# Mixer phase rescheduled: skip products moved from Pool to the Vector engine, convolution and SiLU slots set by tables, PE order of high and low weight matmuls alternated by chunk parity

A Trainium2 kernel in raw Bass, reviewed for correctness before it was run.

## The reference

~~~python
import math
import jax, jax.numpy as jnp
from jax import lax
import numpy as np
D_MODEL = 2048
BATCH = 1
SEQ = 256
DEPTH = 2
D_MIX = D_MODEL
ATTN_WIDTH = D_MIX // 2
ATTN_HEAD_DIM = 128
ATTN_HEADS = ATTN_WIDTH // ATTN_HEAD_DIM
ROPE_DIM = ATTN_HEAD_DIM // 4
ROPE_THETA = 500000.0
MOBA_BLOCK = 256
MOBA_TOPK = 3
Q_CHUNK = 16
SSD_WIDTH = D_MIX - ATTN_WIDTH
SSD_HEAD_DIM = 64
SSD_HEADS = SSD_WIDTH // SSD_HEAD_DIM
SSD_GROUPS = 2
SSD_STATE = 128
SSD_CONV = 4
SSD_CHUNK = 128
CONV_DIM = SSD_WIDTH + 2 * SSD_GROUPS * SSD_STATE
IN_DIM = 3 * ATTN_WIDTH + SSD_WIDTH + CONV_DIM + SSD_HEADS
D_FF = 4 * D_MODEL
NORM_EPS = 1e-6
kernel_name = "hymba_moba_ssd_sandwich_trunk"
def rms_norm(x, gain):
    xf = x.astype(jnp.float32)
    inv = lax.rsqrt(jnp.mean(xf * xf, axis=-1, keepdims=True) + NORM_EPS)
    return (xf * inv).astype(x.dtype) * gain
def partial_rope(t, positions):
    half = ROPE_DIM // 2
    inv_freq = ROPE_THETA ** (-jnp.arange(half, dtype=jnp.float32) / half)
    ang = positions.astype(jnp.float32)[:, None, :, None] * inv_freq
    cos, sin = jnp.cos(ang), jnp.sin(ang)
    x1 = t[..., :half]
    x2 = t[..., half:ROPE_DIM]
    rot = jnp.concatenate([x1 * cos - x2 * sin, x2 * cos + x1 * sin], axis=-1).astype(t.dtype)
    return jnp.concatenate([rot, t[..., ROPE_DIM:]], axis=-1)
def moba_attention(q, k, v, positions):
    B_, H, S, Dh = q.shape
    n_blocks = -(-S // MOBA_BLOCK)
    pad = n_blocks * MOBA_BLOCK - S
    q = partial_rope(q, positions) * (Dh ** -0.5)
    k = partial_rope(k, positions)
    kb = jnp.pad(k, ((0, 0), (0, 0), (0, pad), (0, 0))).reshape(B_, H, n_blocks, MOBA_BLOCK, Dh)
    vb = jnp.pad(v, ((0, 0), (0, 0), (0, pad), (0, 0))).reshape(B_, H, n_blocks, MOBA_BLOCK, Dh)
    k_mean = jnp.mean(kb.astype(jnp.float32), axis=3)
    gate = jnp.einsum('bhsd,bhnd->bhsn', q.astype(jnp.float32), k_mean)
    q_block = jnp.arange(S) // MOBA_BLOCK
    past = jnp.arange(n_blocks)[None, :] < q_block[:, None]
    gate = jnp.where(past, gate, -jnp.inf)
    k_sel = min(MOBA_TOPK, n_blocks)
    _, idx = lax.top_k(gate, k_sel)
    valid = idx < q_block[None, None, :, None]
    n_chunks = S // Q_CHUNK
    q_c = q.reshape(B_, H, n_chunks, Q_CHUNK, Dh).transpose(2, 0, 1, 3, 4)
    idx_c = idx.reshape(B_, H, n_chunks, Q_CHUNK, k_sel).transpose(2, 0, 1, 3, 4)
    val_c = valid.reshape(B_, H, n_chunks, Q_CHUNK, k_sel).transpose(2, 0, 1, 3, 4)
    starts = jnp.arange(n_chunks, dtype=jnp.int32) * Q_CHUNK
    b_ix = jnp.arange(B_)[:, None, None, None]
    h_ix = jnp.arange(H)[None, :, None, None]
    key_off = jnp.arange(MOBA_BLOCK)
    def attend_chunk(args):
        qc, ic, vc, start = args
        own = start // MOBA_BLOCK
        k_g = kb[b_ix, h_ix, ic]
        v_g = vb[b_ix, h_ix, ic]
        k_own = lax.dynamic_index_in_dim(kb, own, axis=2, keepdims=False)
        v_own = lax.dynamic_index_in_dim(vb, own, axis=2, keepdims=False)
        s_sel = jnp.einsum('bhqd,bhqjkd->bhqjk', qc, k_g).astype(jnp.float32)
        s_sel = jnp.where(vc[..., None], s_sel, -jnp.inf).reshape(B_, H, Q_CHUNK, k_sel * MOBA_BLOCK)
        s_own = jnp.einsum('bhqd,bhkd->bhqk', qc, k_own).astype(jnp.float32)
        q_pos = start + jnp.arange(Q_CHUNK)
        k_pos = own * MOBA_BLOCK + key_off
        s_own = jnp.where(k_pos[None, :] <= q_pos[:, None], s_own, -jnp.inf)
        p = jax.nn.softmax(jnp.concatenate([s_sel, s_own], axis=-1), axis=-1).astype(v.dtype)
        p_sel = p[..., :k_sel * MOBA_BLOCK].reshape(B_, H, Q_CHUNK, k_sel, MOBA_BLOCK)
        p_own = p[..., k_sel * MOBA_BLOCK:]
        return (jnp.einsum('bhqjk,bhqjkd->bhqd', p_sel, v_g)
                + jnp.einsum('bhqk,bhkd->bhqd', p_own, v_own))
    out = lax.map(attend_chunk, (q_c, idx_c, val_c, starts))
    return out.transpose(1, 2, 0, 3, 4).reshape(B_, H, S, Dh)
def causal_depthwise_conv(x, w, b):
    K, C = w.shape
    out = lax.conv_general_dilated(x, w[:, None, :], window_strides=(1,), padding=[(K - 1, 0)],
                                   dimension_numbers=('NWC', 'WIO', 'NWC'), feature_group_count=C)
    return out + b
def segsum(x):
    T = x.shape[-1]
    xr = jnp.broadcast_to(x[..., :, None], x.shape + (T,))
    xr = jnp.where(jnp.tril(jnp.ones((T, T), dtype=bool), -1), xr, 0.0)
    cs = jnp.cumsum(xr, axis=-2)
    return jnp.where(jnp.tril(jnp.ones((T, T), dtype=bool)), cs, -jnp.inf)
def ssd_scan(x, a_dt, Bm, Cm):
    B_, S, H, P = x.shape
    G, N = Bm.shape[2], Bm.shape[3]
    E = H // G
    L = SSD_CHUNK
    nc = S // L
    xc = x.reshape(B_, nc, L, G, E, P)
    Bc = Bm.reshape(B_, nc, L, G, N)
    Cc = Cm.reshape(B_, nc, L, G, N)
    a = a_dt.reshape(B_, nc, L, G, E).transpose(0, 3, 4, 1, 2)
    a_cs = jnp.cumsum(a, axis=-1)
    decay_in = jnp.exp(segsum(a)).astype(x.dtype)
    cb = jnp.einsum('bclgn,bcsgn->bcgls', Cc, Bc)
    y_diag = jnp.einsum('bcgls,bgecls,bcsgep->bclgep', cb, decay_in, xc)
    decay_to_end = jnp.exp(a_cs[..., -1:] - a_cs).astype(x.dtype)
    chunk_states = jnp.einsum('bclgn,bgecl,bclgep->bcgepn', Bc, decay_to_end, xc)
    chunk_decay = jnp.exp(a_cs[..., -1]).astype(x.dtype)
    def step(state, inp):
        dec, new = inp
        return state * dec[..., None, None] + new, state
    init = jnp.zeros((B_, G, E, P, N), x.dtype)
    _, prev = lax.scan(step, init, (chunk_decay.transpose(3, 0, 1, 2),
                                    chunk_states.transpose(1, 0, 2, 3, 4, 5)))
    prev = prev.transpose(1, 0, 2, 3, 4, 5)
    y_off = jnp.einsum('bclgn,bcgepn,bgecl->bclgep', Cc, prev, jnp.exp(a_cs).astype(x.dtype))
    return (y_diag + y_off).reshape(B_, S, H, P)
def hybrid_mixer(h, positions, w_in, conv_w, conv_b, dt_bias, a_log, d_skip,
                 attn_out_norm, ssd_out_norm, w_out):
    B_, S, _ = h.shape
    proj = h @ w_in
    o1 = ATTN_WIDTH
    o2 = 2 * ATTN_WIDTH
    o3 = 3 * ATTN_WIDTH
    o4 = o3 + SSD_WIDTH
    o5 = o4 + CONV_DIM
    q, k, v, z, xbc, dt = jnp.split(proj, [o1, o2, o3, o4, o5], axis=-1)
    def heads(t):
        return t.reshape(B_, S, ATTN_HEADS, ATTN_HEAD_DIM).transpose(0, 2, 1, 3)
    attn = moba_attention(heads(q), heads(k), heads(v), positions)
    attn = attn.transpose(0, 2, 1, 3).reshape(B_, S, ATTN_WIDTH)
    attn = rms_norm(attn, attn_out_norm)
    xbc = jax.nn.silu(causal_depthwise_conv(xbc, conv_w, conv_b))
    xs, Bm, Cm = jnp.split(xbc, [SSD_WIDTH, SSD_WIDTH + SSD_GROUPS * SSD_STATE], axis=-1)
    dt = jax.nn.softplus(dt.astype(jnp.float32) + dt_bias.astype(jnp.float32))
    a = -jnp.exp(a_log.astype(jnp.float32))
    xh = xs.reshape(B_, S, SSD_HEADS, SSD_HEAD_DIM)
    y = ssd_scan(xh * dt[..., None].astype(xh.dtype), dt * a,
                 Bm.reshape(B_, S, SSD_GROUPS, SSD_STATE), Cm.reshape(B_, S, SSD_GROUPS, SSD_STATE))
    y = y + d_skip[:, None] * xh
    y = y.reshape(B_, S, SSD_WIDTH) * jax.nn.silu(z)
    y = rms_norm(y.reshape(B_, S, SSD_GROUPS, SSD_WIDTH // SSD_GROUPS),
                 ssd_out_norm.reshape(SSD_GROUPS, SSD_WIDTH // SSD_GROUPS)).reshape(B_, S, SSD_WIDTH)
    mix = jnp.concatenate([attn, y], axis=-1)
    return mix @ w_out
def setup_inputs(seed: int = 0) -> dict:
    key = jax.random.key(seed)
    ks = jax.random.split(key, 18)
    f32 = jnp.float32
    def normal(k, shape, scale):
        return jax.random.normal(k, shape, f32) * scale
    def gain(k, shape):
        return 1.0 + 0.05 * jax.random.normal(k, shape, f32)
    x = jax.random.normal(ks[0], (BATCH, SEQ, D_MODEL), f32)
    offset = jax.random.randint(ks[1], (BATCH, 1), 0, 4096, dtype=jnp.int32)
    positions = offset + jnp.arange(SEQ, dtype=jnp.int32)[None, :]
    dt_init = jnp.exp(jax.random.uniform(ks[9], (DEPTH, SSD_HEADS), f32,
                                         math.log(1e-3), math.log(1e-1)))
    dt_bias = dt_init + jnp.log(-jnp.expm1(-dt_init))
    a_log = jnp.log(jax.random.uniform(ks[10], (DEPTH, SSD_HEADS), f32, 1.0, 16.0))
    return {
        "x": x,
        "positions": positions,
        "pre_mix_norm": gain(ks[2], (DEPTH, D_MODEL)),
        "post_mix_norm": gain(ks[3], (DEPTH, D_MODEL)),
        "pre_mlp_norm": gain(ks[4], (DEPTH, D_MODEL)),
        "post_mlp_norm": gain(ks[5], (DEPTH, D_MODEL)),
        "w_in": normal(ks[6], (DEPTH, D_MODEL, IN_DIM), D_MODEL ** -0.5),
        "conv_w": normal(ks[7], (DEPTH, SSD_CONV, CONV_DIM), SSD_CONV ** -0.5),
        "conv_b": normal(ks[8], (DEPTH, CONV_DIM), 0.01),
        "dt_bias": dt_bias,
        "a_log": a_log,
        "d_skip": gain(ks[11], (DEPTH, SSD_HEADS)),
        "attn_out_norm": gain(ks[12], (DEPTH, ATTN_WIDTH)),
        "ssd_out_norm": gain(ks[13], (DEPTH, SSD_WIDTH)),
        "w_out": normal(ks[14], (DEPTH, D_MIX, D_MODEL), D_MIX ** -0.5),
        "w_up": normal(ks[15], (DEPTH, D_MODEL, D_FF), D_MODEL ** -0.5),
        "w_down": normal(ks[16], (DEPTH, D_FF, D_MODEL), D_FF ** -0.5),
    }
def reference(x, positions, pre_mix_norm, post_mix_norm, pre_mlp_norm, post_mlp_norm,
              w_in, conv_w, conv_b, dt_bias, a_log, d_skip, attn_out_norm, ssd_out_norm,
              w_out, w_up, w_down):
    for l in range(DEPTH):
        h = rms_norm(x, pre_mix_norm[l])
        h = hybrid_mixer(h, positions, w_in[l], conv_w[l], conv_b[l], dt_bias[l], a_log[l],
                         d_skip[l], attn_out_norm[l], ssd_out_norm[l], w_out[l])
        x = x + rms_norm(h, post_mix_norm[l])
        h = rms_norm(x, pre_mlp_norm[l])
        h = jnp.square(jax.nn.relu(h @ w_up[l])) @ w_down[l]
        x = x + rms_norm(h, post_mlp_norm[l])
    return x
_drawn_inputs = setup_inputs
def setup_inputs(seed=0):
    import zlib
    import numpy as np
    out = dict(_drawn_inputs(seed))
    spreads = {}
    factors = {'conv_b': 6.096}
    for name, (base, spread) in spreads.items():
        noise = np.random.default_rng([zlib.crc32(name.encode()), seed]).standard_normal(out[name].shape)
        drawn = base * np.exp(spread * noise) if base else spread * noise
        out[name] = __import__('jax').numpy.asarray(drawn.astype(out[name].dtype))
    for name, factor in factors.items():
        out[name] = (out[name] * factor).astype(out[name].dtype)
    return out
~~~

## The kernel before

This version passed the check below.

Parts that the change does not touch are left out, as marked.

~~~python
from contextlib import ExitStack
import itertools
import numpy as np
import concourse.bass as bass
from concourse import mybir
ALU = mybir.AluOpType
ACT = mybir.ActivationFunctionType
AX = mybir.AxisListType
F32 = mybir.dt.float32
F32R = mybir.dt.float32r
I32 = mybir.dt.int32
BF16 = mybir.dt.bfloat16
P = 128
DEPTH, D, SEQ, DFF = 2, 2048, 256, 8192
TT = SEQ // P
KT = D // P
HEADS, DH, ROPE, THETA = 8, 128, 32, 500000.0
HALF = ROPE // 2
AW = HEADS * DH
SH, SP_, SG, SN, TAPS = 16, 64, 2, 128, 4
SW = SH * SP_
CONV = SW + 2 * SG * SN
EPS = 1e-6
NEG = -3e38
RING = 4
CK = 2
CB = 512
NC = KT // CK
W = CK * CB
WARM = 12
AHEAD = 3
B_XBC, B_Q, B_K, B_V, B_Z, B_OUT, B_MLP = 0, 3, 5, 7, 9, 11, 15
QUARTERS = 4
QB = DFF // QUARTERS // CB
NB = B_MLP + QUARTERS * 2 * QB
MIX_SLOTS = B_MLP * NC
COL_Q, COL_K, COL_V, COL_Z, COL_XBC = 0, AW, 2 * AW, 3 * AW, 3 * AW + SW
COL_DT = COL_XBC + CONV
NCT = CONV // P
G_MIX, G_MLP, G_ATTN, G_SSD = 0, KT, 2 * KT, 2 * KT + AW // P
G_TAP = G_SSD + SW // P
G_BIAS = G_TAP + TAPS * NCT
NPRM = G_BIAS + NCT
PE_DT, PE_DT_TURN, PE_DECAY, PE_XTOK, PE_CB, PE_STATE = 7, 10, 17, 20, 28, 31
PE_SEG = [34 + 2 * i for i in range(8)]
PE_YD = [36 + 2 * i for i in range(8)]
PE_YOFF = [46, 50]
PE_SCORE = [59 + 5 * p for p in range(4)]
PE_PT = [s + 3 for s in PE_SCORE]
PE_PV = [s + 6 for s in PE_SCORE]
PE_ATTNT = [84, 85, 86, 87]
PE_SSDT = [83, 85, 90, 91]
AD_DIAG, AD_DTT, AD_DT, AD_DECAY, AD_XTOK, AD_XDT, AD_CB, AD_STATE = 8, 11, 14, 21, 24, 30, 32, 35
AD_SEG = [38 + 2 * i for i in range(8)]
AD_Y = [42 + 4 * j for j in range(4)]
AD_ROPE = [37, 39, 45, 47, 53, 55, 60, 62]
AD_SOFT = [s + 4 for s in PE_SCORE]
AD_PT = [s + 7 for s in PE_SCORE]
AD_O = [s + 10 for s in PE_SCORE]
AD_ATTN_NORM = 85
AD_ATTNT = [88, 89, 90, 91]
AD_SSDT = [87, 89, 94, 95]
ATTNT_BANK, SSDT_BANK = [0, 1, 3, 0], [2, 2, 2, 3]
X_SUM, X_MS, X_INV, X_EPS, Y_SUM, Y_MS, Y_INV, A_MS, A_INV, S0_MS, S0_INV, S1_MS, S1_INV = range(13)
NST = 13
DT_IN, DT_ABS, DT_EXP, DT_TMP, DT_S, DT_S2, DT, A_DT = range(8)
SQ_X0, SQ_S0, SQ_A, SQ_S1, SQ_Y0, SQ_X1 = 8, 10, 12, 14, 22, 30
SQ_Y1 = SQ_X1 + TT * QB
DVE_LINKS = 38
NORM_PE = {0: (2, 3), 1: (4,), 2: (5,), 3: (6,), 4: (7,)}
NORM_BEFORE = {AHEAD: (0, 1), AHEAD + 1: (2, 3)}
NORM_BEHIND = {AHEAD + 2: (4,), AHEAD + 3: (5,), AHEAD + 4: (6,), AHEAD + 5: (7,)}
def is_first(q, i):
    return type(q) is int and type(i) is int and q == 0 and i == 0
def leaves(b):
    return NC * (b + 1) + AHEAD - 1
def trunk(nc, x, positions, pre_mix_norm, post_mix_norm, pre_mlp_norm, post_mlp_norm, w_in, conv_w,
          conv_b, dt_bias, a_log, d_skip, attn_out_norm, ssd_out_norm, w_out, w_up, w_down, out):
    ctx = ExitStack()
    with ctx:
        def sb(name, shape, dt=F32):
            return ctx.enter_context(nc.sbuf_tensor(name, shape, dt))
        raw = sb("raw", [P, RING, W])
        w_hi = sb("w_hi", [P, RING, W], F32R)
        w_lo = sb("w_lo", [P, RING, W], F32R)
        x_sb = sb("x_sb", [P, TT, D])
        a_both = sb("a_both", [P, KT, 2, SEQ], F32R)
        u_hi = sb("u_hi", [P, KT, SEQ], F32R)
        u_lo = sb("u_lo", [P, KT, SEQ], F32R)
        ybuf = sb("ybuf", [P, TT * D])
        xbcT = sb("xbcT", [P, NCT, SEQ])
        x_tok = sb("x_tok", [P, TT, SW])
        v_tok = sb("v_tok", [P, TT, AW])
        zg = sb("zg", [P, D])
        b_tok = sb("b_tok", [P, SG, SN])
        convr = sb("convr", [P, 2, 2, TAPS - 1 + SEQ])
        wk = sb("wk", [P, 4, CB])
        cbm = sb("cbm", [P, TT * SG, P])
        wdt_both = sb("wdt_both", [P, 2 * KT * SH + P - 2 * SH], F32R)
        ident = sb("ident", [P, P])
        tri = sb("tri", [P, P])
# ... lines 102 to 125 left out
        wide = [ctx.enter_context(nc.psum_tensor(f"wide{i}", [P, 4, CB], F32)) for i in range(2)]
        acc = [[wide[0][:, 2 * i + j] for j in range(2)] for i in range(2)]
        M = [wide[1][:, i] for i in range(4)]
# ... lines 129 to 183 left out
        sem = {n: ctx.enter_context(nc.semaphore(n)) for n in per}
        raw_landed = [ctx.enter_context(nc.semaphore(f"raw_landed{s}")) for s in range(RING)]
        acc_free = [ctx.enter_context(nc.semaphore(f"acc_free{i}")) for i in range(2)]
# ... lines 187 to 189 left out
        x_landed = [ctx.enter_context(nc.semaphore(f"x_landed{c}")) for c in range(4)]
        once = {n: ctx.enter_context(nc.semaphore(n)) for n in names}
        def upto(name, l, n):
            return sem[name], l * per[name] + n
        def chunk(b, c):
            return b * NC + c
        def half_through(l, b, k):
# ... lines 197 to 216 left out
        def pair(i):
            return wide[0][:, 2 * i:2 * i + 2]
        def heads8(a, t, g):
            return a[:, t, g * CB:(g + 1) * CB].rearrange("p (h n) -> p h n", h=SH // SG)
        def per_head(a, g):
            n = SH // SG
            return a[:, g * n:(g + 1) * n].unsqueeze(2).broadcast_to([P, n, SP_])
# ... lines 224 to 234 left out
        def _(sp):
            def load(b, c, src):
                sp.wait_ge(sem["split_done"], chunk(b, c) + 1)
                sp.dma_start(raw[:, c % RING].rearrange("p (k n) -> p k n", k=CK),
                             src.rearrange("(k p) n -> p k n", p=P)).then_inc(raw_landed[c % RING], 16)
            def load_halves(b, w, l, c0):
                for c in range(NC):
                    k, c4 = divmod(c, NC // 2)
                    sp.wait_ge(sem["split_done"], chunk(b, c) + 1)
                    sp.dma_start(raw[:, c % RING].rearrange("p (k n) -> p k n", k=2 * CK),
                                 w[l, c4 * 2 * CK * P:(c4 + 1) * 2 * CK * P, bass.ds(c0 + k * SEQ, SEQ)]
# ... lines 246 to 277 left out
        def _(pool):
# ... lines 279 to 319 left out
            pool.tensor_copy(cmask[:], cmask_w).then_inc(ready, 1)
            pool.tensor_copy(wdt_both[:, 2 * KT * SH:], wdt_w).then_inc(ready, 1)
            pool.wait_ge(once["table_sin"], 2)
            pool.tensor_tensor(tab_turn, tab_sin, tab_sin, ALU.mult).then_inc(step, 1)
            pool.wait_ge(step, 8)
            pool.tensor_scalar(cosT[:], tab_turn, -2.0, 1.0, ALU.mult, ALU.add).then_inc(once["table_ready"], 1)
            pool.memset(row_all[:, DEPTH], 0.0).then_inc(once["row_ready"], 1)
            pool.wait_ge(once["row_landed"], 16 * 3)
            pool.tensor_copy(row[:], row_all[:, 0]).then_inc(once["row_ready"], 1)
            pool.wait_ge(once["row_ready"], 2)
            with pool.Fori(0, DEPTH) as l:
                def power(name, n, k_out, k_in, waited, w_n):
                    pool.wait_ge(*upto(waited, l, w_n))
                    return pool.tensor_tensor(st[:, k_out], st[:, k_in], minus_half[:], ALU.pow)
                pool.wait_ge(sem["mm_done"], RING + chunk(l * NB, 0))
                pool.dma_start(wdt, w_in[bass.ds(l, 1), :, COL_DT:COL_DT + SH]
                               .rearrange("a (k p) n -> p (a k) n", p=P)).then_inc(sem["wdt_landed"], 16)
                power("x_inv", 1, X_INV, X_MS, "x_ms", 1).then_inc(sem["x_inv"], 1)
                pool.wait_ge(*upto("xtok_ready", l, 4))
                for i in range(TT * SG):
                    t, g = divmod(i, SG)
                    pool.tensor_tensor(heads8(ys, t, g), heads8(x_tok, t, g), per_head(row[:, 2], g),
                                       ALU.mult).then_inc(sem["skip_done"], 1)
                def seg_weights(i):
                    t, g, hh = i // 4, i // 2 % 2, i % 2
                    h0 = g * 8 + hh * 4
                    if i >= 2:
                        pool.wait_ge(*upto("seg_mm", l, i - 1))
                    for dst, a, done in ((seg_hi, adt_hi, "sega_hi"), (seg_lo, adt_lo, "sega_ready")):
                        pool.tensor_tensor(four(dst[i % 2]), tri[:].unsqueeze(1).broadcast_to([P, 4, P]),
                                           a[:, t, h0:h0 + 4].bitcast(F32).unsqueeze(2)
                                           .broadcast_to([P, 4, P]), ALU.mult).then_inc(sem[done], 1)
                def rope_cos(r):
                    pool.wait_ge(*upto("rope_swapped", l, r + 1))
                    pool.wait_ge(once["table_ready"], 1)
                    pool.tensor_tensor(qk[0:ROPE, 2 * r:2 * r + 2], qk[0:ROPE, 2 * r:2 * r + 2],
                                       cosT[:].unsqueeze(1).broadcast_to([ROPE, 2, SEQ]),
                                       ALU.mult).then_inc(sem["rope_cos"], 1)
                for slot in range(PE_SEG[0] - 3, AD_ROPE[-1] + 1):
                    if slot + 3 in PE_SEG:
                        seg_weights(PE_SEG.index(slot + 3))
                    if slot + 2 in AD_ROPE:
                        rope_cos(AD_ROPE.index(slot + 2))
                power("ssd", 1, S0_INV, S0_MS, "ssd_ms", 1).then_inc(sem["ssd_inv"], 1)
                power("attn", 1, A_INV, A_MS, "attn_ms", 1).then_inc(sem["attn_inv"], 1)
# ... lines 365 to 367 left out
                pool.wait_ge(*upto("xT_ready", l, 16))
                pool.tensor_copy(row[:].rearrange("p i n -> p (i n)"),
                                 row_all[:].rearrange("p l i n -> p (l i n)")[:, bass.ds(l * (3 * SH) + 3 * SH, 3 * SH)])
                pool.tensor_copy(prm[:], prm_next[:].rearrange("p l n -> p (l n)")[:, bass.ds(l * NPRM, NPRM)])\
# ... lines 372 to 374 left out
        def _(act):
            act.dma_start(tab_pos.bitcast(I32), positions[0].partition_broadcast(ROPE))\
                .then_inc(once["pos_landed"], 16)
            load_parameters(act, "prm_landed", G_MIX, KT, pre_mix_norm)
            load_parameters(act, "prm_landed", G_MLP, KT, pre_mlp_norm)
            load_x(act, 0)
            act.wait_ge(sem["split_done"], RING)
            act.activation(tab_first, mx[0:ROPE, :], ACT.Sin).then_inc(once["table_sin"], 1)
            def round_hi(b, c):
                act.wait_ge(raw_landed[c % RING], (b * (NC // RING) + c // RING + 1) * 16)
                act.wait_ge(sem["mm_done"], chunk(b, c) + 1)
                act.activation(w_hi[:, c % RING], raw[:, c % RING], ACT.Copy).then_inc(sem["hi_ready"], 1)
            round_hi(0, 0)
            act.wait_ge(once["prm_mm"], DEPTH)
# ... lines 389 to 395 left out
            with act.Fori(0, DEPTH) as l:
# ... lines 397 to 405 left out
                def x_hi(n, j, gain):
                    act.wait_ge(*upto("xT_mm", l, 8 * n + j + 1))
                    for kk in range(2):
                        k = 2 * j + kk
                        ins = act.activation(a_hi[:, k], M[j % 4][:, kk * SEQ:(kk + 1) * SEQ], ACT.Copy,
                                             scale=prm[:, gain + k:gain + k + 1])
                    ins.then_inc(sem["xT_hi"], 1)
# ... lines 413 to 432 left out
                for slot in range(AHEAD, MIX_SLOTS + AHEAD):
                    b, c = divmod(slot, NC)
                    norm_turn(0, slot, G_MIX, lambda: round_hi(l * NB + b, c))
                    for i, k in itertools.product(range(1, B_V), range(2)):
                        if slot == half_slot(i, k):
                            act.wait_ge(*half_through(l, i, k))
# ... lines 439 to 442 left out
                    if slot == AD_DIAG:
                        act.wait_ge(*upto("wdt_landed", l, 16))
                        act.activation(wdt_hi, wdt, ACT.Copy).then_inc(sem["wdt_hi_ready"], 1)
                    if slot == leaves(0):
                        act.wait_ge(*upto("diag_mm", l, 1))
                        act.activation(inv_row[:], M[0][:, 0:SEQ], ACT.Copy).then_inc(sem["inv_row_ready"], 1)
                    if slot == AD_DT:
                        act.wait_ge(*upto("dt_abs", l, 1))
                        act.activation(dts[:, DT_EXP], dts[:, DT_ABS], ACT.Exp, scale=-1.0)\
                            .then_inc(sem["dt_exp"], 1)
                        act.activation(row[:, 1], row[:, 1], ACT.Exp).then_inc(sem["row_exp"], 1)
                    if slot == AD_DECAY:
                        act.wait_ge(*upto("decay_mm", l, 1))
                        act.activation(decay[:].rearrange("p a n -> p (a n)"), M[0][:, 0:2 * SH], ACT.Exp)\
                            .then_inc(sem["decay_ready"], 1)
                    for i in range(3):
                        if slot == leaves(i) + 3:
                            act.wait_ge(*upto("conv_step", l, 16 * (i + 1)))
                            act.activation(xbcT[:, 4 * i:4 * i + 4], xbcT[:, 4 * i:4 * i + 4], ACT.Silu)\
                                .then_inc(sem["silu_ready"], 1)
                    for i in range(TT * SG):
                        if slot == AD_XTOK + i:
                            t, g = divmod(i, SG)
                            act.wait_ge(*upto("xtok_mm", l, i + 1))
                            act.activation(x_tok[:, t, g * CB:(g + 1) * CB], M[i][:], ACT.Copy)\
                                .then_inc(sem["xtok_ready"], 1)
                    if slot == AD_CB:
                        act.wait_ge(*upto("btok_mm", l, 1))
                        act.activation(b_tok[:].rearrange("p g n -> p (g n)"), M[0][:, 0:SG * SN], ACT.Copy)\
                            .then_inc(sem["btok_ready"], 1)
                    if slot == AD_STATE:
                        act.wait_ge(*upto("state_mm", l, 1))
# ... lines 475 to 497 left out
                    for i in range(2):
                        if slot == leaves(B_V + i):
                            act.wait_ge(*through(l, B_V + i))
                            for t in range(TT):
                                act.activation(v_tok[:, t, i * CB:(i + 1) * CB], acc[(B_V + i) % 2][t][:], ACT.Copy,
                                               scale=st[:, X_INV, t:t + 1]).then_inc(acc_free[(B_V + i) % 2], 1)
                    for g in range(SG):
                        if slot == leaves(B_Z + g):
                            act.wait_ge(*through(l, B_Z + g))
                            for t in range(TT):
                                act.activation(zs[:, t, g * CB:(g + 1) * CB], acc[(B_Z + g) % 2][t][:], ACT.Silu,
                                               scale=st[:, X_INV, t:t + 1]).then_inc(acc_free[(B_Z + g) % 2], 1)
                        if slot == leaves(B_Z + g) + 1:
                            act.wait_ge(*upto("gated", l, g + 1))
                            for t in range(TT):
# ... lines 513 to 534 left out
                def up_pair(q, i):
                    for j in range(2):
# ... lines 537 to 544 left out
                        if first:
                            assert squares[0] == SQ_X1
                            act.wait_ge(*left(l, B_MLP - 1, 2))
                            load_gain(post_mlp_norm)
                        act.wait_ge(sem["mm_done"], RING + chunk(b + 1, 0))
                        for k in range(2):
                            act.activation(wk[:, k].rearrange("p (m s) -> p m s", m=2),
# ... lines 552 to 584 left out
        def _(pe):
# ... lines 586 to 588 left out
            for l in range(DEPTH):
                pe.transpose(M[2 + l][:, 0:NPRM], probs[0:NPRM, l * P:(l + 1) * P], ident[0:NPRM, 0:NPRM])\
                    .then_inc(once["prm_mm"], 1)
            def take(b, c):
                pe.wait_ge(sem["split_done"], RING + 1 + chunk(b, c))
            def token_chunk(c, banks, s_hi, s_lo, tile_first=False):
                for i in range(CK * TT):
                    kk, t = (i % CK, i // CK) if tile_first else (i // TT, i % TT)
                    k = c * CK + kk
                    wh, wl = (w[:, c % RING, kk * CB:(kk + 1) * CB] for w in (w_hi, w_lo))
                    o = banks[t]
                    sh, sl = (s[:, k, t * P:(t + 1) * P] for s in (s_hi, s_lo))
                    pe.matmul(o, sh, wh, start=(k == 0), stop=False)
                    pe.matmul(o, sh, wl, start=False, stop=False)
                    ins = pe.matmul(o, sl, wh, start=False, stop=(k == KT - 1))
                    if tile_first and i == CK - 1:
                        ins.then_inc(sem["tile_done"], 1)
                ins.then_inc(sem["mm_done"], 1)
            def feature_chunk(c, par, lo_ready=None):
                def o(m):
                    return acc[par][m // 2][:, m % 2 * SEQ:(m % 2 + 1) * SEQ]
                def w(a, kk, m):
                    return a[:, c % RING, kk * CB + m * P:kk * CB + (m + 1) * P]
                if lo_ready:
                    for kk in range(CK):
                        k = c * CK + kk
                        for m in range(CB // P):
                            pe.matmul(o(m), w(w_hi, kk, m), a_hi[:, k], start=(k == 0 and m % 2 == 0), stop=False,
                                      skip_group_check=True)
                            pe.matmul(o(m), w(w_lo, kk, m), a_hi[:, k], start=False, stop=False,
                                      skip_group_check=True)
                    pe.wait_ge(*lo_ready)
                    for kk in range(CK):
                        for m in range(CB // P):
                            ins = pe.matmul(o(m), w(w_hi, kk, m), a_lo[:, c * CK + kk], start=False, stop=False,
                                            skip_group_check=True)
                    ins.then_inc(sem["mm_done"], 1)
                    return
                for kk in range(CK):
                    k = c * CK + kk
                    for m in range(CB // P):
                        pe.matmul(o(m), w(w_hi, kk, m), a_hi[:, k], start=(k == 0 and m % 2 == 0), stop=False,
                                  skip_group_check=True)
                        pe.matmul(o(m), w(w_hi, kk, m), a_lo[:, k], start=False, stop=False, skip_group_check=True)
                        ins = pe.matmul(o(m), w(w_lo, kk, m), a_hi[:, k], start=False, stop=(k == KT - 1),
                                        skip_group_check=True)
                ins.then_inc(sem["mm_done"], 1)
            def half_chunk(c, b):
                k, c4 = divmod(c, NC // 2)
                banks = acc[1 - k]
                def w(a, kk, m):
                    return a[:, c % RING, kk * SEQ + m * P:kk * SEQ + (m + 1) * P]
                pe.wait_ge(sem["hi_ready"], chunk(b, c) + 1)
                for kk in range(2 * CK):
                    kt = c4 * 2 * CK + kk
                    for m in range(2):
                        pe.matmul(banks[m], w(w_hi, kk, m), a_both[:, kt].rearrange("p a s -> p (a s)"),
                                  start=(kt == 0), stop=False, skip_group_check=True)
                take(b, c)
                for kk in range(2 * CK):
                    kt = c4 * 2 * CK + kk
                    for m in range(2):
                        ins = pe.matmul(banks[m][:, 0:SEQ], w(w_lo, kk, m), a_hi[:, kt], start=False,
                                        stop=(kt == KT - 1), skip_group_check=True)
                ins.then_inc(sem["mm_done"], 1)
            def wide_chunk(c, j, b, lo_ready=None):
                def w(a, kk, m):
                    return a[:, c % RING, kk * CB + m * P:kk * CB + (m + 1) * P]
                if lo_ready:
                    take(b, c)
                    for kk in range(CK):
                        k = c * CK + kk
                        for m in range(CB // P):
                            pe.matmul(wide[j][:, m, 0:SEQ], w(w_hi, kk, m), a_hi[:, k], start=(k == 0), stop=False,
                                      skip_group_check=True)
                            pe.matmul(wide[j][:, m, 0:SEQ], w(w_lo, kk, m), a_hi[:, k], start=False, stop=False,
                                      skip_group_check=True)
                    pe.wait_ge(*lo_ready)
                    for kk in range(CK):
                        for m in range(CB // P):
                            ins = pe.matmul(wide[j][:, m, SEQ:2 * SEQ], w(w_hi, kk, m), a_lo[:, c * CK + kk],
                                            start=False, stop=False, skip_group_check=True)
                    ins.then_inc(sem["mm_done"], 1)
                    return
                pe.wait_ge(sem["hi_ready"], chunk(b, c) + 1)
                for kk in range(CK):
                    k = c * CK + kk
                    for m in range(CB // P):
                        pe.matmul(wide[j][:, m], w(w_hi, kk, m), a_both[:, k].rearrange("p a s -> p (a s)"),
                                  start=(k == 0), stop=False, skip_group_check=True)
                take(b, c)
                for kk in range(CK):
                    k = c * CK + kk
                    for m in range(CB // P):
                        ins = pe.matmul(wide[j][:, m, 0:SEQ], w(w_lo, kk, m), a_hi[:, k], start=False,
                                        stop=(k == KT - 1), skip_group_check=True)
                ins.then_inc(sem["mm_done"], 1)
            with pe.Fori(0, DEPTH) as l:
                def x_turn(n, j):
                    if j % 2 == 0:
                        pe.wait_ge(*upto("x_ready", l, 8 * n + j + 2))
                    if j >= 4:
                        pe.wait_ge(*upto("xT_ready", l, 8 * n + j - 3))
                    for kk in range(2):
                        for t in range(TT):
                            k = 2 * j + kk
                            ins = pe.transpose(M[j % 4][:, kk * SEQ + t * P:kk * SEQ + (t + 1) * P],
                                               x_sb[:, t, k * P:(k + 1) * P], ident[:])
                    ins.then_inc(sem["xT_mm"], 1)
                def inv_row_and_dt():
                    pe.wait_ge(once["const_ready"], 7)
# ... lines 700 to 704 left out
                    o = M[1][:, 0:SEQ]
                    for k in range(KT):
                        w = wdt_both[:, k * 2 * SH:k * 2 * SH + P]
                        pe.matmul(o, w, a_hi[:, k], start=(k == 0), stop=False)
                        ins = pe.matmul(o, w, a_lo[:, k], start=False, stop=(k == KT - 1))
                    ins.then_inc(sem["dt_mm"], 1)
                def dt_turn():
# ... lines 712 to 715 left out
                def decays():
                    pe.wait_ge(*upto("adt_ready", l, 1))
                    pe.wait_ge(*upto("inv_row_ready", l, 1))
                    pe.matmul(M[0][:, 0:SH], low[:].bitcast(F32), dts[:, A_DT, 0], start=True, stop=True)
                    pe.matmul(M[0][:, SH:2 * SH], tri[:], dts[:, A_DT, 1], start=True, stop=True)\
                        .then_inc(sem["decay_mm"], 1)
                def x_tokens(i):
                    t, g = divmod(i, SG)
                    pe.wait_ge(*upto("silu_ready", l, g + 1))
                    pe.wait_ge(*upto("decay_ready", l, 1))
# ... lines 726 to 729 left out
                def b_tokens_and_cb():
                    pe.wait_ge(*upto("silu_ready", l, 3))
                    pe.wait_ge(*upto("xtok_ready", l, 4))
                    nx = SW // P
                    for g in range(SG):
                        ins = pe.transpose(M[0][:, g * P:(g + 1) * P], xbcT[:, nx + g, 0:P], ident[:])
                    ins.then_inc(sem["btok_mm"], 1)
# ... lines 737 to 748 left out
                def segment_sums(i):
# ... lines 750 to 754 left out
                    pe.matmul(M[1][:], low[:], seg_hi[i % 2], start=True, stop=False)
                    pe.matmul(M[1][:], low[:], seg_lo[i % 2], start=False, stop=True).then_inc(sem["seg_mm"], 1)
                def y_diagonal(i):
                    t, g, hh = i // 4, i // 2 % 2, i % 2
                    pe.wait_ge(*upto("segm_ready", l, i + 1))
                    if i == 0:
                        pe.wait_ge(*upto("state_ready", l, 1))
                        pe.wait_ge(*upto("xdt_ready", l, 4))
                    if i in (4, 6):
                        pe.wait_ge(*upto("y_added", l, i // 2 - 1))
# ... lines 765 to 942 left out
        def _(dve):
# ... lines 944 to 950 left out
            def split_lo(b, c):
                dve.wait_ge(sem["hi_ready"], chunk(b, c) + 1)
                dve.tensor_tensor(w_lo[:, c % RING], raw[:, c % RING], w_hi[:, c % RING].bitcast(F32),
                                  ALU.subtract).then_inc(sem["split_done"], 1)
# ... lines 955 to 980 left out
            with dve.Fori(0, DEPTH) as l:
# ... lines 982 to 1034 left out
                def dt_steps():
# ... lines 1036 to 1058 left out
                    link(dve.scalar_tensor_tensor(dts[:, A_DT], dts[:, DT], -1.0,
                                                  row[:, 1].unsqueeze(1).broadcast_to([P, TT, SH]),
                                                  ALU.mult, ALU.mult))
                    dve.tensor_copy(adt_hi[:], dts[:, A_DT]).then_inc(sem["adt_hi_ready"], 1)
                    dve.wait_ge(*upto("adt_hi_ready", l, 1))
                    dve.tensor_tensor(adt_lo[:], dts[:, A_DT], adt_hi[:].bitcast(F32), ALU.subtract)\
                        .then_inc(sem["adt_ready"], 1)
                def conv(b, k):
                    n0 = 16 * b + 8 * k
                    dve.wait_ge(*(upto("half_scaled", l, half(b, k)) if b else left(l, 0, k + 1)))
# ... lines 1069 to 1082 left out
                def two(a):
                    return a.rearrange("p (m s) -> p m s", m=2)
                inv_two = inv_row[:].unsqueeze(1).broadcast_to([P, 2, SEQ])
                dve.wait_ge(*upto("prm_ready", l, 1))
                for slot in range(AHEAD, MIX_SLOTS + AHEAD):
                    b, c = divmod(slot, NC)
                    if slot in AD_ROPE:
                        r = AD_ROPE.index(slot)
                        dve.wait_ge(*upto("half_scaled", l, half(B_Q + r // 2, r % 2)))
                        if r:
                            dve.wait_ge(*upto("rope_ready", l, r))
# ... lines 1094 to 1096 left out
                    if slot == AD_DIAG:
# ... lines 1098 to 1102 left out
                        dve.tensor_tensor(wdt_lo, wdt, wdt_hi.bitcast(F32), ALU.subtract)\
                            .then_inc(sem["wdt_ready"], 1)
                    if slot == leaves(0):
                        dve.wait_ge(*through(l, 0))
                        dve.wait_ge(*upto("inv_row_ready", l, 1))
                        for k in range(2):
                            dve.tensor_tensor(convr[:, k, :, TAPS - 1:], two(acc[0][k][:]), inv_two, ALU.mult)\
                                .then_inc(acc_free[0], 1)
                    for i, k in itertools.product(range(1, B_V), range(2)):
                        if slot == half_slot(i, k):
                            dst = half_home(i, k)
                            dve.wait_ge(*upto("right_half", l, half(i, k)))
                            dve.tensor_tensor(dst, pair(1 - k)[:, :, 0:SEQ], dst, ALU.add).then_inc(acc_free[1 - k], 2)
                            dve.wait_ge(*half_left(l, i, k))
                            dve.tensor_tensor(dst, dst, inv_two, ALU.mult).then_inc(sem["half_scaled"], 1)
                    for i, k in itertools.product(range(B_Q), range(2)):
                        if slot == leaves(i) + 1 + k:
                            conv(i, k)
                    if slot == AD_DTT:
                        dve.wait_ge(*upto("dt_mm", l, 1))
                        dve.tensor_copy(dtT, M[1][:, 0:SEQ]).then_inc(sem["dtT_ready"], 1)
                    if slot == AD_DT:
                        dt_steps()
                    if slot == AD_XDT:
                        for i in range(TT * SG):
                            t, g = divmod(i, SG)
                            dve.wait_ge(*upto("skip_done", l, i + 1))
                            dve.tensor_tensor(heads8(x_tok, t, g), heads8(x_tok, t, g), per_head(dts[:, DT, t], g),
                                              ALU.mult).then_inc(sem["xdt_ready"], 1)
                    if slot == AD_XDT + 1:
                        dve.wait_ge(*upto("xdt_ready", l, 4))
                        dve.wait_ge(*upto("decay_ready", l, 1))
                        for g in range(SG):
                            dve.tensor_tensor(wk[:, 2 + g].rearrange("p (h n) -> p h n", n=SP_),
                                              heads8(x_tok, 0, g), per_head(decay[:, 0], g), ALU.mult)\
                                .then_inc(sem["xdd_ready"], 1)
                    if slot == AD_CB:
                        dve.wait_ge(*upto("cb_mm", l, 1))
                        dve.tensor_tensor(cbm[:], four(M[1][:]), tri[:].unsqueeze(1).broadcast_to([P, 4, P]),
                                          ALU.mult).then_inc(sem["cbm_ready"], 1)
                    for i in range(8):
                        if slot == AD_SEG[i]:
                            dve.wait_ge(*upto("sege_ready", l, i + 1))
                            dve.tensor_tensor(four(seg_e), four(seg_e),
                                              cbm[:, i // 2].unsqueeze(1).broadcast_to([P, 4, P]), ALU.mult)\
                                .then_inc(sem["segm_ready"], 1)
                    for j in range(4):
                        if slot == AD_Y[j]:
                            t, g = divmod(j, SG)
                            dve.wait_ge(*upto("yd_mm", l, 2 * j + 2))
                            ysg = ys[:, t, g * CB:(g + 1) * CB]
                            dve.tensor_tensor(ysg, ysg, M[3 * g][:], ALU.add).then_inc(sem["y_added"], 1)
                            if t:
                                dve.wait_ge(*upto("yoff_mm", l, g + 1))
                                dve.tensor_tensor(wk[:, 2 + g].rearrange("p (h n) -> p h n", n=SP_),
                                                  M[2 - g][:].rearrange("p (h n) -> p h n", n=SP_),
                                                  per_head(decay[:, 1], g), ALU.mult).then_inc(sem["yoff_mul"], 1)
                                dve.wait_ge(*upto("yoff_mul", l, g + 1))
                                dve.wait_ge(*upto("y_added", l, j + 1))
                                dve.tensor_tensor(ysg, ysg, wk[:, 2 + g], ALU.add).then_inc(sem["yoff_added"], 1)
                    for r in range(8):
                        if slot == AD_ROPE[r]:
                            dve.stream_shuffle(rope_t, qk[0:ROPE, 2 * r:2 * r + 2],
                                               [(i + HALF) % ROPE for i in range(ROPE)])\
                                .then_inc(sem["rope_swapped"], 1)
# ... lines 1168 to 1278 left out
                def down_pair(q, i):
                    for j in range(2):
# ... lines 1281 to 1289 left out
                        for t in range(TT):
# ... lines 1291 to 1294 left out
                            else:
                                dve.wait_ge(sem["mm_done"], RING + chunk(b + 1, 0))
                            dve.tensor_tensor(yp, yp, down_acc[j][t], ALU.add).then_inc(sem[f"down_left{j}"], 1)
                        if last:
# ... lines 1299 to 1319 left out
_INS = ["x", "positions", "pre_mix_norm", "post_mix_norm", "pre_mlp_norm", "post_mlp_norm", "w_in", "conv_w",
        "conv_b", "dt_bias", "a_log", "d_skip", "attn_out_norm", "ssd_out_norm", "w_out", "w_up", "w_down"]
def kernel(**inputs):
# ... lines 1323 to 1326 left out
    for name in _INS:
        a = np.ascontiguousarray(inputs[name])
        arrays[f"in_{name}"] = a
        args.append(nc.dram_tensor(f"in_{name}", a.shape, mybir.dt.from_np(a.dtype), kind="ExternalInput").ap())
    args.append(nc.dram_tensor("out_0", (1, SEQ, D), F32, kind="ExternalOutput").ap())
# ... lines 1332 to 1335 left out
~~~

## The change

The change aims to shorten the SSD part of the mixer and even out the engines' load. The Pool's four `d_skip` products move to the Vector engine, next to the dt products that overwrite the same `x_tok` tiles. Convolution, SiLU and skip steps get explicit slots (`AD_CONV`, `AD_SILU`, `AD_SKIP`). On the PE, odd chunks run the low-weight matmuls first and even chunks the high-weight ones, with start and stop flags placed to match.

~~~diff
--- before.py
+++ after.py
@@ -52,8 +52,11 @@
 PE_SSDT = [83, 85, 90, 91]
 AD_DIAG, AD_DTT, AD_DT, AD_DECAY, AD_XTOK, AD_XDT, AD_CB, AD_STATE = 8, 11, 14, 21, 24, 30, 32, 35
 AD_SEG = [38 + 2 * i for i in range(8)]
 AD_Y = [42 + 4 * j for j in range(4)]
+AD_CONV = {11: (0, 0), 12: (0, 1), 16: (1, 0), 19: (1, 1), 23: (2, 0), 27: (2, 1)}
+AD_SILU = [13, 21, 28]
+AD_SKIP = [28, 29, 31, 32]
 AD_ROPE = [37, 39, 45, 47, 53, 55, 60, 62]
 AD_SOFT = [s + 4 for s in PE_SCORE]
 AD_PT = [s + 7 for s in PE_SCORE]
 AD_O = [s + 10 for s in PE_SCORE]
@@ -334,13 +337,8 @@
                 pool.wait_ge(sem["mm_done"], RING + chunk(l * NB, 0))
                 pool.dma_start(wdt, w_in[bass.ds(l, 1), :, COL_DT:COL_DT + SH]
                                .rearrange("a (k p) n -> p (a k) n", p=P)).then_inc(sem["wdt_landed"], 16)
                 power("x_inv", 1, X_INV, X_MS, "x_ms", 1).then_inc(sem["x_inv"], 1)
-                pool.wait_ge(*upto("xtok_ready", l, 4))
-                for i in range(TT * SG):
-                    t, g = divmod(i, SG)
-                    pool.tensor_tensor(heads8(ys, t, g), heads8(x_tok, t, g), per_head(row[:, 2], g),
-                                       ALU.mult).then_inc(sem["skip_done"], 1)
                 def seg_weights(i):
                     t, g, hh = i // 4, i // 2 % 2, i % 2
                     h0 = g * 8 + hh * 4
                     if i >= 2:
@@ -455,9 +453,9 @@
                         act.wait_ge(*upto("decay_mm", l, 1))
                         act.activation(decay[:].rearrange("p a n -> p (a n)"), M[0][:, 0:2 * SH], ACT.Exp)\
                             .then_inc(sem["decay_ready"], 1)
                     for i in range(3):
-                        if slot == leaves(i) + 3:
+                        if slot == AD_SILU[i]:
                             act.wait_ge(*upto("conv_step", l, 16 * (i + 1)))
                             act.activation(xbcT[:, 4 * i:4 * i + 4], xbcT[:, 4 * i:4 * i + 4], ACT.Silu)\
                                 .then_inc(sem["silu_ready"], 1)
                     for i in range(TT * SG):
@@ -637,20 +635,30 @@
                 k, c4 = divmod(c, NC // 2)
                 banks = acc[1 - k]
                 def w(a, kk, m):
                     return a[:, c % RING, kk * SEQ + m * P:kk * SEQ + (m + 1) * P]
-                pe.wait_ge(sem["hi_ready"], chunk(b, c) + 1)
-                for kk in range(2 * CK):
-                    kt = c4 * 2 * CK + kk
-                    for m in range(2):
-                        pe.matmul(banks[m], w(w_hi, kk, m), a_both[:, kt].rearrange("p a s -> p (a s)"),
-                                  start=(kt == 0), stop=False, skip_group_check=True)
-                take(b, c)
-                for kk in range(2 * CK):
-                    kt = c4 * 2 * CK + kk
-                    for m in range(2):
-                        ins = pe.matmul(banks[m][:, 0:SEQ], w(w_lo, kk, m), a_hi[:, kt], start=False,
-                                        stop=(kt == KT - 1), skip_group_check=True)
+                def high_weights():
+                    for kk in range(2 * CK):
+                        kt = c4 * 2 * CK + kk
+                        for m in range(2):
+                            ins = pe.matmul(banks[m], w(w_hi, kk, m), a_both[:, kt].rearrange("p a s -> p (a s)"),
+                                            start=(kt == 0), stop=(kt == KT - 1), skip_group_check=True)
+                    return ins
+                def low_weights():
+                    for kk in range(2 * CK):
+                        for m in range(2):
+                            ins = pe.matmul(banks[m][:, 0:SEQ], w(w_lo, kk, m), a_hi[:, c4 * 2 * CK + kk],
+                                            start=False, stop=False, skip_group_check=True)
+                    return ins
+                if c % 2 == 0:
+                    pe.wait_ge(sem["hi_ready"], chunk(b, c) + 1)
+                    high_weights()
+                    take(b, c)
+                    ins = low_weights()
+                else:
+                    take(b, c)
+                    low_weights()
+                    ins = high_weights()
                 ins.then_inc(sem["mm_done"], 1)
             def wide_chunk(c, j, b, lo_ready=None):
                 def w(a, kk, m):
                     return a[:, c % RING, kk * CB + m * P:kk * CB + (m + 1) * P]
@@ -669,20 +677,31 @@
                             ins = pe.matmul(wide[j][:, m, SEQ:2 * SEQ], w(w_hi, kk, m), a_lo[:, c * CK + kk],
                                             start=False, stop=False, skip_group_check=True)
                     ins.then_inc(sem["mm_done"], 1)
                     return
-                pe.wait_ge(sem["hi_ready"], chunk(b, c) + 1)
-                for kk in range(CK):
-                    k = c * CK + kk
-                    for m in range(CB // P):
-                        pe.matmul(wide[j][:, m], w(w_hi, kk, m), a_both[:, k].rearrange("p a s -> p (a s)"),
-                                  start=(k == 0), stop=False, skip_group_check=True)
-                take(b, c)
-                for kk in range(CK):
-                    k = c * CK + kk
-                    for m in range(CB // P):
-                        ins = pe.matmul(wide[j][:, m, 0:SEQ], w(w_lo, kk, m), a_hi[:, k], start=False,
-                                        stop=(k == KT - 1), skip_group_check=True)
+                def high_weights():
+                    for kk in range(CK):
+                        k = c * CK + kk
+                        for m in range(CB // P):
+                            ins = pe.matmul(wide[j][:, m], w(w_hi, kk, m), a_both[:, k].rearrange("p a s -> p (a s)"),
+                                            start=(k == 0), stop=(k == KT - 1), skip_group_check=True)
+                    return ins
+                def low_weights():
+                    for kk in range(CK):
+                        k = c * CK + kk
+                        for m in range(CB // P):
+                            ins = pe.matmul(wide[j][:, m, 0:SEQ], w(w_lo, kk, m), a_hi[:, k], start=False, stop=False,
+                                            skip_group_check=True)
+                    return ins
+                if c % 2 == 0:
+                    pe.wait_ge(sem["hi_ready"], chunk(b, c) + 1)
+                    high_weights()
+                    take(b, c)
+                    ins = low_weights()
+                else:
+                    take(b, c)
+                    low_weights()
+                    ins = high_weights()
                 ins.then_inc(sem["mm_done"], 1)
             with pe.Fori(0, DEPTH) as l:
                 def x_turn(n, j):
                     if j % 2 == 0:
@@ -1114,24 +1133,25 @@
                             dve.wait_ge(*upto("right_half", l, half(i, k)))
                             dve.tensor_tensor(dst, pair(1 - k)[:, :, 0:SEQ], dst, ALU.add).then_inc(acc_free[1 - k], 2)
                             dve.wait_ge(*half_left(l, i, k))
                             dve.tensor_tensor(dst, dst, inv_two, ALU.mult).then_inc(sem["half_scaled"], 1)
-                    for i, k in itertools.product(range(B_Q), range(2)):
-                        if slot == leaves(i) + 1 + k:
-                            conv(i, k)
+                    if slot in AD_CONV:
+                        conv(*AD_CONV[slot])
                     if slot == AD_DTT:
                         dve.wait_ge(*upto("dt_mm", l, 1))
                         dve.tensor_copy(dtT, M[1][:, 0:SEQ]).then_inc(sem["dtT_ready"], 1)
                     if slot == AD_DT:
                         dt_steps()
+                    if slot in AD_SKIP:
+                        i = AD_SKIP.index(slot)
+                        t, g = divmod(i, SG)
+                        dve.wait_ge(*upto("xtok_ready", l, 4))
+                        dve.tensor_tensor(heads8(ys, t, g), heads8(x_tok, t, g), per_head(row[:, 2], g),
+                                          ALU.mult).then_inc(sem["skip_done"], 1)
+                        dve.tensor_tensor(heads8(x_tok, t, g), heads8(x_tok, t, g), per_head(dts[:, DT, t], g),
+                                          ALU.mult).then_inc(sem["xdt_ready"], 1)
                     if slot == AD_XDT:
-                        for i in range(TT * SG):
-                            t, g = divmod(i, SG)
-                            dve.wait_ge(*upto("skip_done", l, i + 1))
-                            dve.tensor_tensor(heads8(x_tok, t, g), heads8(x_tok, t, g), per_head(dts[:, DT, t], g),
-                                              ALU.mult).then_inc(sem["xdt_ready"], 1)
-                    if slot == AD_XDT + 1:
-                        dve.wait_ge(*upto("xdt_ready", l, 4))
+                        dve.wait_ge(*upto("xdt_ready", l, 2))
                         dve.wait_ge(*upto("decay_ready", l, 1))
                         for g in range(SG):
                             dve.tensor_tensor(wk[:, 2 + g].rearrange("p (h n) -> p h n", n=SP_),
                                               heads8(x_tok, 0, g), per_head(decay[:, 0], g), ALU.mult)\
@@ -1148,8 +1168,9 @@
                                 .then_inc(sem["segm_ready"], 1)
                     for j in range(4):
                         if slot == AD_Y[j]:
                             t, g = divmod(j, SG)
+                            dve.wait_ge(*upto("skip_done", l, j + 1))
                             dve.wait_ge(*upto("yd_mm", l, 2 * j + 2))
                             ysg = ys[:, t, g * CB:(g + 1) * CB]
                             dve.tensor_tensor(ysg, ysg, M[3 * g][:], ALU.add).then_inc(sem["y_added"], 1)
                             if t:
~~~

## The check

The check is the build for the chip, then a run in the instruction-level simulator with its race detector on. The run must end, and the outputs must be finite and agree with the reference within bounds. The ways it can end:

A. it passes
B. a data race: two accesses to the same memory (SBUF, PSUM or DRAM) that nothing orders, a PSUM bank conflict among them
C. a semaphore race: a wait that different increments can meet, or an increment or clear that is not ordered with a wait and can change what the wait sees
D. deadlock or hang: instructions wait on each other for ever, whether the build finds the cycle, the simulator stops, or the run times out
E. NaN or inf turns up in an output or on the way
F. wrong values: finite, but they differ from the reference by more than the check allows
G. a read of memory that was never written or still holds another tile's data, or an access out of bounds
H. the build refuses the kernel: no space, an operand or instruction that the hardware rules do not allow, or a check of the builder such as low-precision accumulation
I. the chip stops the program with an error

## The review, before the run

**PE order in `half_chunk` and `wide_chunk`.** The start flag sits on the high matmul with `kt == 0` or `k == 0`. That occurs only in chunks 0 and 4 of a half block, or chunk 0 of a wide block. All are even, so high runs first there. The stop flag falls in chunks 3 and 7, or chunk 7. These are odd, so high runs last and covers the whole bank. Low matmuls carry `start=False`, so none clears the written bits that the Trainium skill's PSUM page ties to the first matmul of a group. Safe.

**PE waits.** Odd chunks drop the `hi_ready` wait and call `take(b, c)` first. `split_lo` itself waits for `hi_ready` before incrementing `split_done`, so `w_hi` is ordered through it. `mm_done` still rises once per chunk, on the last matmul. Safe.

**Convolution.** The order of `(b, k)` is unchanged, so `conv_step` counts are too. `conv` waits for `half_scaled`, which the Vector engine itself raises at `half_slot`. Half a block is four chunks and `AHEAD` is 3, so those slots should be about 14, 18, 22 and 26, against 16, 19, 23 and 27. The scaling code also precedes `conv` within a slot. The last SiLU, at 28, follows slot 27. No cycle found.

**Skip and dt products.** `AD_SKIP` begins at slot 28, after ACT finishes `x_tok` in slots 24 to 27, and waits for `xtok_ready` 4. The skip product reads `x_tok` before the dt product overwrites it on the same in-order engine. No wait separates them. `xdt_ready` 2 covers tile 0 for the `wk` products at slot 30. PE waits for 4 before `y_diagonal`. The new `skip_done` wait covers the later `ys` read. `row[:, 2]` comes from the same copy whose other columns `dt_steps` already reads.

**Pool after the removal: the least trusted place.** The deleted block contained `pool.wait_ge(*upto("xtok_ready", l, 4))`. Besides guarding `x_tok`, it was Pool's only visible ordering between `power("x_inv", ...)` and `seg_weights`. The old chain was:

- `adt_ready` gates `decays()`;
- `decay_mm` gates `decay_ready`;
- `x_tokens` waits for `decay_ready`;
- `xtok_mm` gates `xtok_ready`.

It therefore implied that `adt_hi` and `adt_lo` had been written.

Pool now goes from `power("x_inv", ...)` straight to `for slot in range(PE_SEG[0] - 3, ...)`. These slots are only Python unrolling; Pool waits on no chunk counter there. The first is 31, and 31 + 3 = 34 is in `PE_SEG`, so `seg_weights(0)` is issued at once.

Inside it, `if i >= 2` guards the only wait, on `seg_mm`. Nothing waits for `adt_hi_ready` or `adt_ready`, yet the multiply reads `a[:, t, h0:h0 + 4]` from both tensors. `seg_weights(1)`, two slots on, has no wait of its own either. No rope slot comes before it, since the first `rope_cos` is at 35.

The Vector engine writes `adt_hi` and `adt_lo` in `dt_steps` at `AD_DT` = 14. `x_inv` is needed by `AD_DIAG` = 8. So Pool can read both tensors about six chunks before they are written. `x_inv` is upstream of the dt projection, so it cannot order Pool after that projection's result.

In layer 0 the read finds never-written bytes, which the simulator fills with NaN. In layer 1 it would find the previous layer's decays. The later `dve.tensor_copy(adt_hi[:], dts[:, A_DT])` then conflicts with Pool's unordered read. `sega_ready` makes PE wait for Pool's products, but does not make those products use valid inputs.

The race detector should report the unordered Pool read and Vector write when `dt_steps` runs. A check on NaN at each instruction could report sooner. Repair: have Pool wait on `upto("adt_ready", l, 1)` before `seg_weights(0)`.

Chances: A 4%, B 56%, C 2%, D 3%, E 19%, F 3%, G 11%, H 1%, I 1%.

Forecast: B

## The result

The version read memory that it had not written, or went out of bounds.

~~~text
RuntimeError: Attempt to read data for sbuf tensor adt_hi (id: 42) accessed memory that's uninitialized
~~~

## The repair

A later version passed the same check. Against the failing version:

~~~diff
--- before.py
+++ after.py
@@ -335,18 +335,20 @@
                     pool.wait_ge(*upto(waited, l, w_n))
                     return pool.tensor_tensor(st[:, k_out], st[:, k_in], minus_half[:], ALU.pow)
                 pool.wait_ge(sem["mm_done"], RING + chunk(l * NB, 0))
                 pool.dma_start(wdt, w_in[bass.ds(l, 1), :, COL_DT:COL_DT + SH]
                                .rearrange("a (k p) n -> p (a k) n", p=P)).then_inc(sem["wdt_landed"], 16)
                 power("x_inv", 1, X_INV, X_MS, "x_ms", 1).then_inc(sem["x_inv"], 1)
                 def seg_weights(i):
                     t, g, hh = i // 4, i // 2 % 2, i % 2
                     h0 = g * 8 + hh * 4
+                    if i == 0:
+                        pool.wait_ge(*upto("adt_ready", l, 1))
                     if i >= 2:
                         pool.wait_ge(*upto("seg_mm", l, i - 1))
                     for dst, a, done in ((seg_hi, adt_hi, "sega_hi"), (seg_lo, adt_lo, "sega_ready")):
                         pool.tensor_tensor(four(dst[i % 2]), tri[:].unsqueeze(1).broadcast_to([P, 4, P]),
                                            a[:, t, h0:h0 + 4].bitcast(F32).unsqueeze(2)
                                            .broadcast_to([P, 4, P]), ALU.mult).then_inc(sem[done], 1)
                 def rope_cos(r):
                     pool.wait_ge(*upto("rope_swapped", l, r + 1))
                     pool.wait_ge(once["table_ready"], 1)
~~~

## Why

**The fault.** The change deletes four `d_skip` products from Pool, and the wait in front of them goes too:

`pool.wait_ge(*upto("xtok_ready", l, 4))`

That wait guarded `x_tok`, but it also kept Pool behind the writes of `adt_hi` and `adt_lo`. The chain it closed can be read from the code:

- `dt_steps` writes `adt_hi`, waits for `adt_hi_ready`, then writes `adt_lo` and raises `adt_ready`.
- `decays()` on the PE waits for `adt_ready` and raises `decay_mm`.
- ACT waits for `decay_mm` and raises `decay_ready`.
- `x_tokens(i)` waits for `decay_ready`. The lines that raise `xtok_mm` are left out.
- ACT waits for `xtok_mm` and raises `xtok_ready`.

So four counts of `xtok_ready` implied finished decay inputs.

After the change, the next Pool work behind `power("x_inv", ...)` is the unrolled loop `for slot in range(PE_SEG[0] - 3, AD_ROPE[-1] + 1)`. `slot` is a Python number there, and Pool waits on nothing for it. The first value is 34 - 3 = 31, and `slot + 3 in PE_SEG` holds, so `seg_weights(0)` is issued at once. The first `rope_cos` comes at slot 37 - 2 = 35.

In `seg_weights` the only wait stands under `if i >= 2`, so trip 0 has none. Its first product is the first pair of the tuple, `seg_hi` with `adt_hi`. In layer 0 nothing has yet written `adt_hi`: the Vector engine does so in `dt_steps`, at slot `AD_DT` = 14 of its own loop, behind the dt projection. Pool got there first, and the simulator stopped at that read:

`Attempt to read data for sbuf tensor adt_hi (id: 42) accessed memory that's uninitialized`

The tensor named agrees with the order of the tuple. The write that would have completed a race with this read had not been reached, so the uninitialised read came first.

**The repair.** Two lines are added to `seg_weights`:

`if i == 0:`
`pool.wait_ge(*upto("adt_ready", l, 1))`

They restore the lost order directly. `adt_ready` rises on the `adt_lo` subtraction, which the Vector engine issues only after waiting for `adt_hi_ready`, so one wait covers both tensors. Pool's stream is in order, so a wait at trip 0 also holds back trips 1 to 7. The target is counted per layer by `upto`, so the wait holds in each layer. The repair cures the fault: it orders the read behind its producer and changes nothing in the checker or in the memory's contents.

The repair shown touches nothing else. The alternated matmul order, the `AD_CONV` and `AD_SILU` tables, the skip products on the Vector engine and the `skip_done` wait all stay, and that version passed. None of them had to change for the failure to go away; moving the skip products mattered only because their Pool wait was deleted with them.

**Not settled.** The failing run stopped at its first bad read, so the effect in layer 1, where `adt_hi` would hold layer 0's decays, was not run. How long before `dt_steps` Pool issued the product is not shown; only that it came before the write.

## On a chip

Yes, it would do harm: nothing in the printed code holds Pool back until `adt_hi` and `adt_lo` are written, so it could multiply `tri` by whatever bytes lie in `adt_hi` and `adt_lo`, and in layer 1 by the previous layer's decays, giving wrong segment sums that no printed instruction would report. This rests on the code and on the Trainium skill's page "Trainium Architecture — The Big Picture", which calls unsynchronised concurrent access to the same memory a real hazard; it was not run on a chip.

## The review in hindsight

The review named the cause and the repair that later passed, but chose B instead of G. The deciding step was to ask what else the deleted wait had ordered, and then to find that `seg_weights(0)` has no wait of its own.

The wrong step is "The race detector should report the unordered Pool read and Vector write when `dt_steps` runs." That rests the forecast on the run getting as far as the write; the next sentence allowed an earlier stop, but by a check on NaN, not by the read itself. The review's own text had already put the read before `AD_DT` = 14 and said "In layer 0 the read finds never-written bytes". A first read of memory with no earlier writer can stop the run by itself, before a second access exists to race with. `adt_hi` is written only in `dt_steps` in the printed code and layer 0 is the first trip, which pointed to G.

A smaller flaw is the estimate of "about six chunks". It rests on where `x_inv` is used, and most of the Vector engine's lines at `AD_DIAG` are left out.

## What to carry to other kernels

When work moves off an engine together with its wait, list every later instruction on that engine and find which of them relied on the wait through a longer chain of semaphores. Check that each of those still stands behind a wait, its own or an earlier one in the same stream, for the writer of what it reads and for the last user of what it overwrites. When predicting the symptom, ask whether the unordered read can come before the first write ever made to that memory: in the run above the uninitialised read was what was reported.
